# A change to a kernel

A Trainium2 kernel in raw Bass. Each change is traced through the code before it is run; then its result is given, and at the end why.

## The inputs

From the reference program:

~~~python
D_MODEL = 1024
BATCH = 1
SEQ = 128
DEPTH = 2
DEC_BATCH = 1
DEC_SEQ = 256
PAST_LEN = 128
GRID_W = 64
N_EVEN = (DEPTH + 1) // 2
N_ODD = DEPTH // 2
ROPE_THETA = 10000.0
Q_BLOCK = 128
EPS = 1e-6
DN_ALPHA = (2 * DEPTH) ** 0.25
DN_BETA = (8 * DEPTH) ** -0.25
H_A = 4
D_A = 64
H_B = 8
B_NOPE = 64
B_ROPE = 32
B_V = 64
B_QRANK = 256
B_KVRANK = 128
H_C = 8
G_C = 2
D_C = 64
H_D = 8
D_D = 64
NA_ROWS = 8
NA_COLS = 16
PEER_HEADS = 8
PEER_KEYS = 128
PEER_EXPERTS = PEER_KEYS * PEER_KEYS
PEER_DKEY = 256
PEER_TOPK = 16
PEER_CHUNK = 128
EVEN_SIZES = (H_A * 2 * D_A, H_A * 2 * D_A, H_A * 2 * D_A, B_QRANK, B_KVRANK, B_ROPE)
ODD_SIZES = (H_C * D_C, G_C * D_C, G_C * D_C, H_D * D_D, H_D * D_D, H_D * D_D)
EVEN_IN = 3 * H_A * 2 * D_A + B_QRANK + B_KVRANK + B_ROPE
ODD_IN = H_C * D_C + 2 * G_C * D_C + 3 * H_D * D_D
EVEN_MIX = H_A * 2 * D_A + H_B * B_V
ODD_MIX = H_C * D_C + H_D * D_D
kernel_name = 'hybrid_diffusion_prefix_step'
~~~

The reference program's inputs, by name, type and shape:

~~~text
x_prompt: float32 [1, 128, 1024]
x_sample: float32 [1, 256, 1024]
cache_a_k: float32 [1, 1, 128, 4, 2, 64]
cache_a_v: float32 [1, 1, 128, 4, 128]
cache_b_ckv: float32 [1, 1, 128, 128]
cache_b_kr: float32 [1, 1, 128, 32]
cache_c_k: float32 [1, 1, 128, 2, 64]
cache_c_v: float32 [1, 1, 128, 2, 64]
cache_d_k: float32 [1, 1, 128, 8, 64]
cache_d_v: float32 [1, 1, 128, 8, 64]
c: float32 [1, 1024]
c_ctx: float32 [1024]
w_mod: float32 [2, 1024, 6144]
b_mod: float32 [2, 6144]
ln1_g: float32 [2, 1024]
ln1_b: float32 [2, 1024]
ln2_g: float32 [2, 1024]
ln2_b: float32 [2, 1024]
ev_w_in: float32 [1, 1024, 1952]
ev_lam_q1: float32 [1, 64]
ev_lam_k1: float32 [1, 64]
ev_lam_q2: float32 [1, 64]
ev_lam_k2: float32 [1, 64]
ev_g_sub: float32 [1, 128]
ev_g_cq: float32 [1, 256]
ev_w_uq: float32 [1, 256, 768]
ev_g_ckv: float32 [1, 128]
ev_w_ukv: float32 [1, 128, 1024]
ev_w_out: float32 [1, 1024, 1024]
od_w_in: float32 [1, 1024, 2304]
od_g_qn: float32 [1, 64]
od_g_kn: float32 [1, 64]
od_rpb: float32 [1, 8, 15, 31]
od_w_out: float32 [1, 1024, 1024]
pk_w_q: float32 [2, 1024, 2048]
pk_k1: float32 [2, 128, 128]
pk_k2: float32 [2, 128, 128]
pk_u: float32 [2, 16384, 1024]
pk_v: float32 [2, 16384, 1024]
~~~

## The kernel

This version passes the check below. Parts that the changes do not touch are left out, as marked.

~~~python
from contextlib import ExitStack
import concourse.bass as bass
from concourse import mybir
F32 = mybir.dt.float32
U32 = mybir.dt.uint32
F32R = mybir.dt.float32r
F16 = mybir.dt.float16
ALU = mybir.AluOpType
ACT = mybir.ActivationFunctionType
AX = mybir.AxisListType
P = 128
D = 1024
KC = D // P
NT = 3
TOK = NT * P
LAYERS = 2
# ... lines 17 to 20 left out
RING = 4
# ... lines 22 to 24 left out
QUARTER = 32
PIECE = TOK // QUARTER
G_N = QUARTER * TOK
SPILL = 64
G_SCALE = 16384.0
IN_W = (1952, 2304)
# ... lines 31 to 33 left out
MOD_STAGES = {"mod_b": (4, 8), "mod_c": (12, 6), "mod_d": (18, 6)}
# ... lines 35 to 70 left out
Q_GL = 2 * G_N
Q_OA = Q_GL + 2 * TOK
OA_N = KEYS * PIECE // 2
OB_N = QUARTER * PIECE // 2
# ... lines 75 to 78 left out
ARENA = max(A_N, Q_IT + 2 * TOK)
A_GT, A_LN, A_DIAG, A_WORK = A_QT, A_KT, A_P, A_QT + 2 * D
Q_GT, Q_LN, Q_DIAG, Q_WORK = 3 * D, 5 * D, 7 * D, 8 * D
SIGNALS = {
    **dict.fromkeys(("h_turned",), [6, 6, 6, 6]),
# ... lines 84 to 90 stand in the diff
    **dict.fromkeys(("rows_ps",), [2, 2, 2, 2]),
    **dict.fromkeys(("g_ps", "g_ready", "oh_ready", "e2_ready", "gelu", "w_full", "w_hi", "w_ready"), [128, 128]),
    **dict.fromkeys(("s_ps", "qs_ready"), [16, 16]),
    **dict.fromkeys(("s_ready",), [12, 12]),
    **dict.fromkeys(("pr_evicted",), [12, 15]),
    **dict.fromkeys(("o_turned", "oT_hi", "oT_ready"), [6, 6]),
    **dict.fromkeys(("it_ready", "pick_ps"), [3, 3]),
    **dict.fromkeys(("picked", "tv_ready", "tv_exp"), [1, 1]),
}
def since(name, n):
    return sum(SIGNALS[name][:n])
def build(nc, a):
    ctx = ExitStack()
    with ctx:
        sems = {}
        def sem(name):
            if name not in sems:
                sems[name] = ctx.enter_context(nc.semaphore(name))
            return sems[name]
        def sb(name, n):
            return ctx.enter_context(nc.sbuf_tensor(name, [P, n], F32))
        ring = sb("ring", RING * 1024)
        arena = sb("arena", ARENA)
        X = sb("x", 3 * D)
        def sbr(name, n):
            return ctx.enter_context(nc.sbuf_tensor(name, [P, n], F32R))
        ring_hi, ring_lo = sbr("ring_hi", RING * 1024), sbr("ring_lo", RING * 1024)
# ... lines 118 to 120 left out
        const = sb("const", C_N)
        rows = sb("rows", R_N)
        mod = sb("mod", MODS * 2)
        bmod = sb("bmod", MODS)
        cT = sb("cT", 16)
        cs = sb("cs", 16)
# ... lines 127 to 132 stand in the diff
        rr = sb("rr", 24)
        lam = sb("lam", 6)
        ss = sb("ss", 32)
        ss2 = sb("ss2", 32)
        ps = ctx.enter_context(nc.psum_tensor("ps", [P, 8, 512], F32))
# ... lines 138 to 144 left out
        Xv = X[:, :].rearrange("p (t d) -> p t d", t=NT)
# ... lines 146 to 148 left out
        modv = mod[:, :].rearrange("p (c l j k) -> p l j k c", c=2, l=LAYERS, j=6)
        def gate_room(n):
            return ar(Q_GT if n % 2 else A_GT, 2 * D).rearrange("p (c d) -> p c d", c=2)
        def norm_room(n):
            return ar(Q_LN if n % 2 else A_LN, 2 * D)
        def diag_room(n, c):
            return work_room(n) if c == 0 else ar(Q_DIAG if n % 2 else A_DIAG, D)
        def work_room(n):
            return ar(Q_WORK if n % 2 else A_WORK, D)
        def f32(x):
            return x.bitcast(F32)
        slot = [ring[:, n * 1024:(n + 1) * 1024] for n in range(RING)]
        slot_hi = [ring_hi[:, n * 1024:(n + 1) * 1024] for n in range(RING)]
        slot_lo = [ring_lo[:, n * 1024:(n + 1) * 1024] for n in range(RING)]
        GL = ar(Q_GL, 2 * TOK).rearrange("p (s t) -> p s t", s=2)
# ... lines 164 to 186 left out
        for l in range(LAYERS):
            for stage, chunks in ((("in", l), 4 * -(-IN_W[l] // 512)),
                                  *((m, 4 * MOD_STAGES[m][1]) for m in (("mod_b", "mod_c"), ("mod_d",))[l]),
                                  (("out", l), 8), (("q", l), 16), (("uv", l), 2 * KEYS)):
                start[stage], size[stage] = total, chunks
                total += chunks
        def turn_of(c):
            return c // RING + 1
        def loaded(pos):
            return sem(f"slot_loaded{pos}")
        def mod_used(pos):
            return sem(f"mod_used{pos}")
        def hi_done(pos):
            return sem(f"slot_hi{pos}")
        def lo_done(pos):
            return sem(f"slot_lo{pos}")
        def used(pos):
            return sem(f"slot_used{pos}")
        ROUNDS = SPILL // 2
        COND = (0, 1, 1)
# ... lines 207 to 245 left out
        gl_dram = nc.dram_tensor("gelu_half", (SPILL, P, TOK), F32, kind="Internal").ap()
# ... lines 247 to 250 left out
        def _(sp):
            def load(pos, src, turn):
                sp.wait_ge(lo_done(pos), turn)
                sp.dma_start(slot[pos], src).then_inc(loaded(pos), 16)
            def stream(stage, src):
                for c in range(src.shape[0]):
                    g = start[stage] + c
                    if g < RING:
                        sp.wait_ge(mod_used(g), MOD_FIRST)
                        sp.dma_start(slot[g], src[c]).then_inc(loaded(g), 16)
                    else:
                        load(g % RING, src[c], g // RING)
            for g in range(MOD_FIRST):
                for s in range(RING):
                    if g:
                        sp.wait_ge(mod_used(s), g)
                    sp.dma_start(slot[s], a["w_mod"][g * RING + s]).then_inc(loaded(s), 16)
            for l in range(LAYERS):
                stream(("in", l), a[f"w_in{l}"])
                if l:
                    sp.wait_ge(sem("skew"), 16)
                    for r in range(4):
                        for h in range(8):
# ... lines 274 to 277 left out
                            sp.dma_start(dst, src).then_inc(sem("bias_in"), 16)
                for stage in (("mod_b", "mod_c"), ("mod_d",))[l]:
                    first, groups = MOD_STAGES[stage]
                    stream(stage, a["w_mod"][RING * first:RING * (first + groups)])
# ... lines 282 to 284 left out
                b0 = start["uv", l] // RING
                groups = SPILL // 4
                def store(i, s):
                    sp.wait_ge(sem("gelu"), i * 4 + (since("gelu", l) + s + 1))
                    sp.dma_start(gl_dram[i * 4 + s], GL[:, s % 2, :]).then_inc(sem(f"gl_stored{s % 2}"), 16)
                def fetch(i, s):
                    sp.wait_ge(sem("w_ready"), i * 4 + (since("w_ready", l) + s + 1))
                    sp.dma_start(GL[:, s % 2, :], gl_dram[i * 4 + (s + 2)]).then_inc(sem(f"gl_loaded{s % 2}"), 16)
                for c in range(8):
                    load(c % 4, u[c], b0 + c // 4)
                with sp.Fori(0, groups - 2) as i:
# ... lines 296 to 308 stand in the diff
                        load(s, v[i * 4 + (8 + s)], i + (b0 + groups + 2))
                for s, src in enumerate((u[SPILL], u[SPILL + 1], v[SPILL], u[SPILL + 2])):
                    fetch(groups - 2, s)
                    load(s, src, b0 + 2 * groups)
                for s in range(2):
                    fetch(groups - 1, s)
                load(0, v[SPILL + 1], b0 + 2 * groups + 1)
                with sp.Fori(1, ROUNDS - 1) as i:
                    load(1, u[i * 2 + (SPILL + 1)], i + (b0 + 2 * groups))
                    load(2, v[i * 2 + SPILL], i + (b0 + 2 * groups))
                    load(3, u[i * 2 + (SPILL + 2)], i + (b0 + 2 * groups))
                    load(0, v[i * 2 + (SPILL + 1)], i + (b0 + 2 * groups + 1))
                for pos, src in ((1, u[KEYS - 1]), (2, v[KEYS - 2]), (3, v[KEYS - 1])):
                    load(pos, src, b0 + 2 * groups + ROUNDS - 1)
        @block.gpsimd
        def _(pool):
# ... lines 325 to 329 left out
            pool.dma_start(Xv, a["x"].rearrange("(t p) d -> p t d", p=P)).then_inc(sem("x_in"), 16)
# ... lines 331 to 335 left out
            def split(first, last):
                def four(t):
                    for s in range(RING):
                        pool.wait_ge(hi_done(s), t + 1)
                        pool.tensor_tensor(slot_lo[s], slot[s], f32(slot_hi[s]), ALU.subtract
                                           ).then_inc(lo_done(s), 1)
                first, last = first // RING, min(last, total) // RING
                if last - first > 4:
                    with pool.Fori(first, last) as t:
                        four(t)
                else:
                    for t in range(first, last):
                        four(t)
            def ahead(stage, first=0, last=None):
                split(start[stage] + first + RING, start[stage] + (size[stage] if last is None else last) + RING)
            def features(n):
                for t in range(NT):
                    pool.wait_ge(sem("xhi_act"), since("xhi_act", n) + t + 1)
                    r = slice(P * t, P * t + P)
                    pool.tensor_tensor(xl[:, 4:8, r], HF[:, 4:8, r], f32(xh[:, 4:8, r]), ALU.subtract
                                       ).then_inc(sem("xlo_pool"), 1)
# ... lines 357 to 362 stand in the diff
                features(n)
                pool.dma_start(TAB, a["table"]).then_inc(sem("table_in"), 16)
                if l == 0:
                    pool.dma_start(CA[:, 0, :], a["cache_a_k"]).then_inc(sem("cache0"), 16)
# ... lines 367 to 374 left out
                ahead(("in", l))
# ... lines 376 to 391 left out
                for stage in (("mod_b", "mod_c"), ("mod_d",))[l]:
                    ahead(stage)
                pool.wait_ge(sem(f"state{l}"), 64)
                pool.wait_ge(sem("o_ready"), since("o_ready", n + 1) + 24)
# ... lines 396 to 402 stand in the diff
                ahead(("uv", l), 0, late)
# ... lines 404 to 409 stand in the diff
            pool.wait_ge(sem("y_out"), 16 * NT)
        @block.tensor
        def _(pe):
            mm = pe.matmul
            pe.wait_ge(sem("silu_ready"), 1)
            csv = cs[:, :].rearrange("p (k c) -> p k c", k=KC)
            def parts(out, x, y, first, last, check=False):
                mm(out, x[0], y[0], start=first, stop=False, skip_group_check=check)
                mm(out, x[0], y[1], start=False, stop=False, skip_group_check=check)
                return mm(out, x[1], y[0], start=False, stop=last, skip_group_check=check)
# ... lines 420 to 428 left out
            def mod_chunk(stage, n):
                g, q = MOD_STAGES[stage][0] + n // 4, n % 4
                c = start[stage] + n
                pe.wait_ge(lo_done(c % RING), turn_of(c))
                if q == 0:
                    pe.wait_ge(sem("mod_rows"), g - 1)
                for k in range(2):
                    x = cs_parts[:, 4 * (2 * q + k):4 * (2 * q + k) + P]
                    r = slice(512 * k, 512 * k + 512)
                    mm(ps[:, 6 + g % 2, :], x, slot_hi[c % RING][:, r], start=(q == 0 and k == 0), stop=False)
                    ins = mm(ps[:, 6 + g % 2, :], x, slot_lo[c % RING][:, r], start=False, stop=(q == 3 and k == 1))
                ins.then_inc(used(c % RING), 1)
# ... lines 441 to 450 left out
            def turn(name, src, first_wait):
                for t in range(NT):
                    first_wait(t)
                    for q in range(2):
                        for k in range(4):
                            ins = pe.transpose(ps[:, 2 * t + q, P * k:P * k + P], src(t, P * (4 * q + k)), ident)
                        ins.then_inc(sem(name), 1)
# ... lines 458 to 461 left out
            def project(stage, width, columns, between=None):
                groups = (width + 511) // 512
# ... lines 464 to 472 left out
                for g in range(groups):
# ... lines 474 to 477 left out
                    if g < groups - 1:
                        for q in range(4):
                            pe.wait_ge(lo_done((c + q) % RING), turn_of(c + q))
# ... lines 481 to 486 left out
                            ins.then_inc(used((c + q) % RING), 1)
                    else:
                        for t in range(NT):
                            bank_free(t)
                            for q in range(4):
                                if t == 0:
                                    pe.wait_ge(lo_done((c + q) % RING), turn_of(c + q))
                                ins = share(g, q, t)
                                if t == NT - 1:
                                    ins.then_inc(used((c + q) % RING), 1)
# ... lines 497 to 503 left out
            def columns_of(pos, out):
# ... lines 505 to 508 left out
                ins.then_inc(used(pos), 1)
# ... lines 510 to 589 left out
            def retrieve(l):
                pe.wait_ge(sem("keys_in"), 16 * (l + 1))
                for c in range(17):
                    if c < 16:
                        g = start["q", l] + c
                        pe.wait_ge(lo_done(g % RING), turn_of(g))
# ... lines 596 to 616 left out
            def experts(l):
                b0 = start["uv", l] // RING
                groups = SPILL // 4
                at = {name: since(name, l) for name in ("gelu", "w_ready", "g_ps", "g_ready", "oh_ready")}
                def build(p, bank, free):
                    pe.wait_ge(sem("oh_ready"), p + (at["oh_ready"] + 1))
                    if free is not None:
                        pe.wait_ge(sem("g_ready"), p + (at["g_ready"] + free))
# ... lines 625 to 632 left out
                def hidden(pos, turn, bank, gelus):
                    pe.wait_ge(lo_done(pos), turn)
# ... lines 635 to 637 left out
                def outer(pos, turn, odd, ready, first=False, last=False):
                    pe.wait_ge(lo_done(pos), turn)
# ... lines 640 to 646 left out
                    ins.then_inc(used(pos), 1)
# ... lines 648 to 661 left out
                pe.wait_ge(sem("g_ready"), at["g_ready"] + QUARTER)
                pe.wait_ge(sem("gelu"), at["gelu"] + SPILL)
                def four(i, first):
                    for s in range(4):
                        build(i * 4 + (QUARTER + s), 7, 0)
                        outer(s, i + (b0 + groups + 1), s % 2, i * 4 + (at["w_ready"] + s + 1), first and s == 0)
                four(0, True)
                with pe.Fori(1, groups) as i:
                    four(i, False)
                b1 = b0 + 2 * groups
                hidden(0, b1 + 1, 6, None)
                def step(i, s, piece, last=False, gates=None):
                    j = i * 2 + s
                    if not last:
                        hidden(1 + 2 * s, i + (b1 + 1), 6, j + (at["gelu"] + SPILL + 1))
                    if piece:
                        build(j + 3 * QUARTER, 7, 0)
                    if gates is not None:
                        if gates == 0:
                            pe.wait_ge(sem("g_ready"), at["g_ready"] + 4 * QUARTER)
# ... lines 682 to 684 left out
                    if last:
                        outer(3, i + (b1 + 1), s, j + (at["w_ready"] + SPILL + 1), last=True)
                    else:
                        outer((2 + 2 * s) % 4, i + (b1 + 1 + s), s, j + (at["w_ready"] + SPILL + 1))
                with pe.Fori(0, ROUNDS // 2) as i:
                    for s in range(2):
                        step(i, s, True)
                with pe.Fori(ROUNDS // 2, ROUNDS - 2) as i:
                    for s in range(2):
                        step(i, s, False)
                for i in (ROUNDS - 2, ROUNDS - 1):
                    for s in range(2):
                        step(i, s, False, i == ROUNDS - 1 and s == 1, 2 * (i - ROUNDS + 2) + s)
            pe.wait_ge(sem("const_in"), 16)
            for l in range(LAYERS):
                n = 2 * l
                turn("h_turned", lambda t, c: Xv[:, t, c:c + P], lambda t: pe.wait_ge(sem("x_in"), 16) if l == 0 else
                     pe.wait_ge(sem(f"x_ready{n}"), t + 1))
                if l == 0:
                    mod_columns(0)
                project(("in", l), IN_W[l], lambda t: wait_h(n, t))
                if l == 0:
                    for m in range(4):
                        mod_chunk("mod_b", m)
                pe.wait_ge(sem("pr_evicted"), since("pr_evicted", l + 1))
                pe.wait_ge(sem(f"prep{l}"), 1)
# ... lines 711 to 722 left out
                turn("o_turned", lambda t, c: out_rows(l, t, c, P), lambda t: pe.wait_ge(sem("sub_normed"), t + 1) if l == 0 else None)
                mod_columns(l + 1)
                for q in range(2):
                    gate(n, 0, q, 6 + q)
                def second_gate():
                    for q in range(2):
                        pe.wait_ge(sem("gt_evicted"), since("gt_evicted", n) + q + 1)
                        gate(n, 1, q, 6 + q)
                project(("out", l), D, lambda t: pe.wait_ge(sem("oT_ready"), since("oT_ready", l) + 2 * t + 2),
                        second_gate)
                turn("h_turned", lambda t, c: Xv[:, t, c:c + P], lambda t: pe.wait_ge(sem(f"x_ready{n + 1}"), t + 1))
                wait_h(n + 1)
                retrieve(l)
                experts(l)
        @block.scalar
        def _(act):
            fn = act.activation
            act.wait_ge(sem("cT_in"), 16)
            fn(cs[:, :], cT[:, :], ACT.Exp, scale=-1.0).then_inc(sem("silu_exp"), 1)
            def mod_rows(g, rows):
                if g:
                    act.wait_ge(sem("mod_out"), 16 * g)
                fn(MROW[0:rows, :], ps[0:rows, 6 + g % 2, :], ACT.Copy).then_inc(sem("mod_rows"), 1)
# ... lines 746 to 759 left out
            fn(lam[:, 2:4], lam[:, 0:2], ACT.Exp).then_inc(sem("lam_exp"), 1)
            def high(pos, turn):
                act.wait_ge(loaded(pos), turn * 16 + 16 * MOD_FIRST)
                fn(slot_hi[pos], slot[pos], ACT.Copy).then_inc(hi_done(pos), 1)
            def done(c):
                act.wait_ge(used(c % RING), turn_of(c))
                if c + RING < total:
                    high(c % RING, turn_of(c + RING))
            def mod_done(stage, n):
                done(start[stage] + n)
                if n % 4 == 3:
                    mod_rows(MOD_STAGES[stage][0] + n // 4, 4)
            for s in range(RING):
                high(s, 1)
            def features(n):
                l, w = n // 2, n % 2
                act.wait_ge(sem("mod_ready"), (1, 2, 2, 3)[n])
                if n:
                    act.wait_ge(sem(f"state{(n - 1) // 2}"), 64)
                for t in range(NT):
                    r = slice(P * t, P * t + P)
                    act.wait_ge(sem("h_turned"), since("h_turned", n) + 2 * t + 2)
                    for k in range(4):
                        ins = fn(HF[:, 4 + k, r], ps[:, 2 * t + 1, P * k:P * k + P], ACT.Identity,
                                 scale=modv[:, l, 3 * w + 1, 4 + k, COND[t]:COND[t] + 1],
                                 bias=modv[:, l, 3 * w, 4 + k, COND[t]:COND[t] + 1])
                    ins.then_inc(sem("h_act"), 1)
                    act.wait_ge(sem("h_act"), since("h_act", n) + t + 1)
                    fn(xh[:, 4:8, r], HF[:, 4:8, r], ACT.Copy).then_inc(sem("xhi_act"), 1)
            def gate_row(n, m, bank):
                act.wait_ge(sem("gt_ps"), since("gt_ps", n) + m + 1)
                fn(gate_room(n)[:, m // 2, 512 * (m % 2):512 * (m % 2) + 512], ps[:, bank, :], ACT.Copy
                   ).then_inc(sem("gt_evicted"), 1)
            def attention(l, g, mods=None):
                d, nk, kmap, scale = group(l, g)
                for n in range(1, 8 + nk, 2):
                    act.wait_ge(sem("qk_ps"), since("qk_ps", 2 * l + g) + n + 1)
                    if n < 8:
                        fn(QT[0:d, n, :], ps[0:d, 6 + n % 2, 0:TOK], ACT.Copy).then_inc(sem("qkT_act"), 1)
                    else:
                        fn(KT[0:d, n - 8, :], ps[0:d, 6 + n % 2, :], ACT.Copy).then_inc(sem("qkT_act"), 1)
                N = len(JOBS)
                biased = l == 1 and g == 1
                for i in range(N + 2):
# ... lines 804 to 813 left out
                    if i >= 2:
# ... lines 815 to 820 left out
                        fn(PT[:, m % 2, 0:kn], ps[:, 2 + m % 2, 0:kn], ACT.Copy).then_inc(sem("pT_ready"), 1)
                    if mods and 1 <= i <= N:
                        mod_done(mods[0], mods[1] + i - 1)
            def root(dst, src, scale, wait, done, pieces=1):
                act.wait_ge(sem(wait), pieces)
                fn(dst, src, ACT.Sqrt, scale=scale, bias=epsc).then_inc(sem(done), 1)
            def queries(l):
                for c in range(17):
                    if c < 16:
                        g = start["q", l] + c
                        act.wait_ge(used(g % RING), turn_of(g))
                        if c >= 2:
                            act.wait_ge(sem("s_ps"), since("s_ps", l) + c - 1)
                        fn(ar(Q_QS, 2 * TOK)[:, TOK * (c % 2):TOK * (c % 2) + TOK], ps[:, 6 + c % 2, 0:TOK],
                           ACT.Copy).then_inc(sem("qs_ready"), 1)
                        done(g)
                    if c >= 1 and c % 4 == 0:
                        cg = c // 4 - 1
                        act.wait_ge(sem("s_ps"), since("s_ps", l) + 4 * cg + 4)
                        for t in range(NT):
                            o = Q_S + t * 2048 + 512 * cg
                            fn(ar(o, 512), ps[:, t + 3 * (cg % 2), :], ACT.Copy
                               ).then_inc(sem("s_ready"), 1)
            def experts(l):
                b0 = start["uv", l] // RING
                groups = SPILL // 4
                b1 = b0 + 2 * groups
                at = {name: since(name, l) for name in ("gelu", "w_ready", "g_ps", "g_ready")}
                def gelu(pos, turn, bank, s):
                    act.wait_ge(used(pos), turn)
                    fn(GL[:, s, :], ps[:, bank, 0:TOK], ACT.Gelu).then_inc(sem("gelu"), 1)
                def part(p, bank, half, col):
                    act.wait_ge(sem("g_ps"), p + (at["g_ps"] + 1))
                    gv = ar(G_N * half, G_N).rearrange("p (e t) -> p e t", e=QUARTER)
                    fn(gv[:, :, bass.ds(col, PIECE)],
                       ps[:, bank, 0:PIECE * QUARTER].rearrange("p (t e) -> p e t", t=PIECE), ACT.Copy
                       ).then_inc(sem("g_ready"), 1)
                def early(i, s, piece=False, first=False):
                    if not first:
                        act.wait_ge(sem(f"gl_stored{s % 2}"), i * 32 + (16 * (s // 2) + 8 * SPILL * l))
# ... lines 861 to 870 left out
                fn(ar(Q_TV, 384), ar(Q_TV, 384), ACT.Exp).then_inc(sem("tv_exp"), 1)
# ... lines 872 to 882 left out
                for quarter in range(2):
                    if quarter:
                        act.wait_ge(sem("w_ready"), at["w_ready"] + QUARTER)
                    with act.Fori(quarter * groups // 2, (quarter + 1) * groups // 2) as i:
                        for s in range(4):
                            part(i * 4 + (QUARTER + s), 7, 1 - quarter,
                                 i * (4 * PIECE) + PIECE * (s - QUARTER * quarter))
                            act.wait_ge(used(s), i + (b0 + groups + 1))
                            high(s, i + (b0 + groups + 2))
                act.wait_ge(sem("w_ready"), at["w_ready"] + SPILL - 1)
                gelu(0, b1 + 1, 6, 0)
                high(0, b1 + 2)
                def step(i, s, piece, last=False, gates=None):
                    j = i * 2 + s
                    more = not (l == LAYERS - 1 and gates is not None)
                    if not last:
                        act.wait_ge(sem("w_ready"), j + (at["w_ready"] + SPILL))
# ... lines 900 to 902 left out
                    if piece:
                        part(j + 3 * QUARTER, 7, 1, i * (2 * PIECE) + PIECE * s)
                    if gates is not None:
                        gate_row(2 * l + 1, gates, 7)
                    pos = 3 if last else (2 + 2 * s) % 4
                    act.wait_ge(used(pos), i + (b1 + 1 + (0 if last else s)))
                    if more or gates < 1:
                        high(pos, i + (b1 + 2 + (0 if last else s)))
                act.wait_ge(sem("w_ready"), at["w_ready"] + 2 * QUARTER)
                with act.Fori(0, ROUNDS // 2) as i:
                    for s in range(2):
                        step(i, s, True)
                with act.Fori(ROUNDS // 2, ROUNDS - 2) as i:
                    for s in range(2):
                        step(i, s, False)
                for i in (ROUNDS - 2, ROUNDS - 1):
# ... lines 919 to 924 stand in the diff
                for g in range((IN_W[l] + 511) // 512):
                    w = min(512, IN_W[l] - 512 * g)
                    last = g == (IN_W[l] + 511) // 512 - 1
                    if not last:
                        for q in range(4):
                            done(start["in", l] + 4 * g + q)
                    for t in range(NT):
# ... lines 932 to 941 stand in the diff
                    root(ss2[:, 0:3], ss[:, 0:3], 1 / 256, "cq_ss", "cq_root")
                    root(ss2[:, 3:6], ss[:, 3:6], 1 / 128, "ckv_ss", "ckv_root")
                    for m in range(4):
                        mod_done("mod_b", m)
                    for k in range(2):
                        act.wait_ge(sem("c_ps"), k + 1)
                        fn(cqT[:, TOK * k:TOK * k + TOK], ps[:, k, 0:TOK], ACT.Copy).then_inc(sem("cT_ready"), 1)
                    act.wait_ge(sem("c_ps"), 3)
                    fn(ckvT[:, :], ps[:, 2, :], ACT.Copy).then_inc(sem("cT_ready"), 1)
                    m = 0
                    for t in range(NT):
                        for q in range(2):
                            act.wait_ge(sem("up_ps"), m + 1)
                            w = 512 - 256 * q
                            fn(QR[:, t, 512 * q:512 * q + w], ps[:, 4 + m % 4, 0:w], ACT.Copy
                               ).then_inc(sem("up_ready"), 1)
                            m += 1
                    for b in range(4):
                        for q in range(2):
                            act.wait_ge(sem("up_ps"), m + 1)
                            kv = ps[:, 4 + m % 4, :].rearrange("p (h j n) -> p h j n", h=4, j=2)
                            fn(KR[:, b, 4 * q:4 * q + 4, 0:64], kv[:, :, 0, :], ACT.Copy)
                            fn(VR[:, b, 256 * q:256 * q + 256].rearrange("p (h n) -> p h n", h=4), kv[:, :, 1, :],
# ... lines 965 to 974 left out
                for b in range(6):
                    act.wait_ge(sem("o_turned"), since("o_turned", l) + b + 1)
                    t, q = b // 2, b % 2
                    fn(xh[:, 4 * q:4 * q + 4, P * t:P * t + P], ps[:, b, :].rearrange("p (k n) -> p k n", k=4),
# ... lines 979 to 999 stand in the diff
            def link(ins):
                linked[0] += 1
                ins.then_inc(sem("dve_link"), 1)
                dve.wait_ge(sem("dve_link"), linked[0])
            tt, ts, stt = dve.tensor_tensor, dve.tensor_scalar, dve.scalar_tensor_tensor
            dve.memset(lam[:, 5:6], EPS).then_inc(sem("eps_set"), 1)
            dve.wait_ge(sem("silu_exp"), 1)
            link(ts(cs[:, :], cs[:, :], 1.0, None, ALU.add))
            link(dve.reciprocal(cs[:, :], cs[:, :]))
            tt(cs[:, :], cs[:, :], cT[:, :], ALU.mult).then_inc(sem("silu_ready"), 1)
# ... lines 1010 to 1015 left out
            link(tt(csp[:, :, 1, :], csv, f32(csp[:, :, 0, :]), ALU.subtract))
            dve.wait_ge(sem("small_in"), 48)
            for j in range(2):
                link(tt(ar(A_TMP + 64 * j, 64), lq(2 * j), lq(2 * j + 1), ALU.mult))
            dve.tensor_reduce(lam[:, 0:2], ar(A_TMP, 128).rearrange("p (j n) -> p j n", j=2), AX.X, ALU.add
                              ).then_inc(sem("lam_dots"), 1)
            def mod_columns(b):
# ... lines 1023 to 1025 left out
                link(tt(mv3[:, :, m0:m0 + m], ps[:, 7, 0:2 * m].rearrange("p (c m) -> p c m", c=2),
                        bmod[:, m0:m0 + m].unsqueeze(1).to_broadcast([P, 2, m]), ALU.add))
                for at in range(KC, MODS, 3 * KC):
                    if m0 <= at < m0 + m:
                        ins = ts(mv3[:, :, at:at + KC], mv3[:, :, at:at + KC], 1.0, None, ALU.add)
# ... lines 1031 to 1034 left out
            link(tt(lam[:, 4:5], lam[:, 3:4], lam[:, 2:3], ALU.subtract))
            link(ts(lam[:, 4:5], lam[:, 4:5], -LAM_INIT, None, ALU.add))
            link(ts(rows[:, R_SUB:R_SUB + 128], rows[:, R_SUB:R_SUB + 128], 1.0 - LAM_INIT, None, ALU.mult))
            def features(n):
                l, w = n // 2, n % 2
                if n:
                    dve.wait_ge(sem(f"state{(n - 1) // 2}"), 64)
                for t in range(NT):
                    r = slice(P * t, P * t + P)
                    dve.wait_ge(sem("h_turned"), since("h_turned", n) + 2 * t + 1)
                    for k in range(4):
                        ins = ts(HF[:, k, r], ps[:, 2 * t, P * k:P * k + P],
                                 modv[:, l, 3 * w + 1, k, COND[t]:COND[t] + 1],
                                 modv[:, l, 3 * w, k, COND[t]:COND[t] + 1], ALU.mult, ALU.add)
                    link(ins)
                    link(dve.tensor_copy(xh[:, 0:4, r], HF[:, 0:4, r]))
                    tt(xl[:, 0:4, r], HF[:, 0:4, r], f32(xh[:, 0:4, r]), ALU.subtract).then_inc(sem("xlo_dve"), 1)
            def diagonals(n):
                l, w = n // 2, n % 2
                for c in range(2):
                    tt(diag_room(n, c).rearrange("p (k n) -> p k n", k=KC),
                       ident.unsqueeze(1).to_broadcast([P, KC, P]),
                       modv[:, l, 3 * w + 2, :, c:c + 1].to_broadcast([P, KC, P]), ALU.mult
                       ).then_inc(sem("diag"), 1)
            def out_columns(l):
                for b in range(6):
# ... lines 1061 to 1063 left out
                    tt(xl[:, 4 * q:4 * q + 4, r], ps[:, b, :].rearrange("p (k n) -> p k n", k=4),
                       f32(xh[:, 4 * q:4 * q + 4, r]), ALU.subtract).then_inc(sem("oT_ready"), 1)
            def norm(n):
# ... lines 1067 to 1070 left out
                lnv = norm_room(n).rearrange("p (j d) -> p j d", j=2)
                def residual(t):
                    if n % 2:
                        dve.wait_ge(used(3), turn_of(start["uv", n // 2] + 2 * KEYS - 1))
                    else:
                        c = start["out", n // 2]
                        if t == 0:
                            dve.wait_ge(used((c + 3) % RING), turn_of(c + 3))
                        if t < NT - 1:
                            dve.wait_ge(sem("rows_ps"), since("rows_ps", n + 1) + t + 1)
                        else:
                            dve.wait_ge(used((c + 7) % RING), turn_of(c + 7))
                    for q in range(2):
                        ins = tt(tmp[:, 512 * q:512 * q + 512], ps[:, t + 3 * q, :],
                                 gtv[:, COND[t], 512 * q:512 * q + 512], ALU.mult)
                    link(ins)
                    link(stt(Xv[:, t, :], Xv[:, t, :], ALPHA, tmp, ALU.mult, ALU.add))
                    for q in range(2):
# ... lines 1089 to 1107 stand in the diff
                def over(v):
                    return v.unsqueeze(1).to_broadcast([P, heads, v.shape[-1]])
                tt(tmp[:, :, 0:half], x[:, :, half:2 * half], over(sinv[:, 0:half]), ALU.mult)
                link(tt(tmp[:, :, half:2 * half], x[:, :, 0:half], over(sinv[:, half:2 * half]), ALU.mult))
                link(tt(x, x, over(cosv), ALU.mult))
                ins = tt(x, x, tmp, ALU.add)
                if done:
                    ins.then_inc(sem(done), 1)
# ... lines 1116 to 1119 left out
            def prep0():
# ... lines 1121 to 1126 left out
                for at, w, off, r, name in ((1536, 256, 0, R_CQ, "cq"), (1792, 128, 3, R_CKV, "ckv")):
                    x = PR[:, :, at:at + w]
                    tmp = TMP[:, 0:3 * w].rearrange("p (t n) -> p t n", t=NT)
                    link(tt(tmp, x, x, ALU.mult))
                    dve.tensor_reduce(ss[:, off:off + 3], tmp, AX.X, ALU.add).then_inc(sem(f"{name}_ss"), 1)
                    dve.wait_ge(sem(f"{name}_ss"), 1)
                for at, w, off, r, name in ((1536, 256, 0, R_CQ, "cq"), (1792, 128, 3, R_CKV, "ckv")):
# ... lines 1134 to 1136 left out
                    link(tt(x, x, ss2[:, off:off + 3].unsqueeze(2).to_broadcast([P, NT, w]), ALU.mult))
                    tt(x, x, rows[:, r:r + w].unsqueeze(1).to_broadcast([P, NT, w]), ALU.mult
# ... lines 1139 to 1147 left out
            def prep1():
# ... lines 1149 to 1154 left out
                dve.tensor_reduce(sv, tmp, AX.X, ALU.add).then_inc(sem("c_ss"), 1)
# ... lines 1156 to 1171 left out
            def attention(l, g):
                d, nk, kmap, scale = group(l, g)
# ... lines 1174 to 1188 left out
                for i in range(N + 3):
# ... lines 1190 to 1210 left out
                    if m >= 0:
# ... lines 1212 to 1219 left out
                        if subtracted:
                            stt(dst, src, rr[:, m:m + 1], dst, ALU.mult, ALU.add).then_inc(sem("o_ready"), 1)
                        else:
                            ts(dst, src, rr[:, m:m + 1], None, ALU.mult).then_inc(sem("o_ready"), 1)
            def sub_norm():
                dve.wait_ge(sem("o_ready"), since("o_ready", 0) + 24)
                for t in range(NT):
# ... lines 1227 to 1229 left out
                    dve.tensor_reduce(ss[:, 4 * t:4 * t + 4], tmp, AX.X, ALU.add).then_inc(sem("sub_ss"), 1)
# ... lines 1231 to 1238 left out
            def retrieve(l):
# ... lines 1240 to 1298 left out
                tt(ar(Q_ID + 768, 384).rearrange("p (m n) -> p m n", n=TOPK), Tf,
                   ss2[:, 0:24].unsqueeze(2).to_broadcast([P, 24, TOPK]), ALU.mult).then_inc(sem("picked"), 1)
            def experts(l):
                b0 = start["uv", l] // RING
                groups = SPILL // 4
                b1 = b0 + 2 * groups
# ... lines 1305 to 1307 left out
                tt(IT16[:, 3, :], ar(Q_W32, TOK), IT16[:, 2, :], ALU.subtract).then_inc(sem("weights_split"), 1)
                dve.wait_ge(sem("weights_split"), l + 1)
                def one_hots(p, quarter, col, first=False):
# ... lines 1311 to 1313 left out
                    ob = ar(Q_OB, 2 * OB_N).bitcast(F16).rearrange("p (j e t) -> p j e t", j=2,
                                                                                      e=QUARTER)
                    e2 = ar(Q_E2, OB_N).bitcast(F16).rearrange("p (e t) -> p e t", e=QUARTER)
                    if not first:
                        dve.wait_ge(sem("oh_ready"), p + at["oh_ready"])
                    tt(e2, it(1, QUARTER), IOT[:, QUARTER * quarter:QUARTER * quarter + QUARTER, :], ALU.is_equal
# ... lines 1320 to 1322 left out
                    tt(oa, it(0, KEYS), IOT[:, :, :], ALU.is_equal)
                    dve.wait_ge(sem("e2_ready"), p + (at["e2_ready"] + 1))
                    tt(ob[:, 0], e2, it(2, QUARTER), ALU.mult)
                    tt(ob[:, 1], e2, it(3, QUARTER), ALU.mult).then_inc(sem("oh_ready"), 1)
                def product(e, s, odd, half, col, pos, turn):
                    w = GL[:, s, :]
                    stt(w, w, 1.0 / G_SCALE, ar(G_N * half, G_N)[:, bass.ds(col, TOK)], ALU.mult, ALU.mult
                        ).then_inc(sem("w_full"), 1)
                    dve.wait_ge(used(pos), turn)
# ... lines 1332 to 1334 left out
                    dve.wait_ge(sem("w_hi"), e + (at["w_hi"] + 1))
                    tt(lo, w, f32(hi), ALU.subtract).then_inc(sem("w_ready"), 1)
                for s in range(4):
                    one_hots(s, 0, PIECE * s, s == 0)
# ... lines 1339 to 1352 stand in the diff
                                    (s + 2) % 4, i + (b0 + groups + (s >= 2)))
                def step(i, s, quarter, col):
                    j = i * 2 + s
                    if quarter == 2:
                        one_hots(j + 3 * QUARTER, 3, i * (2 * PIECE) + PIECE * s)
                    dve.wait_ge(sem("gelu"), j + (at["gelu"] + SPILL + 1))
                    product(j + SPILL, s, s, quarter % 2, col, 2 - 2 * s, i + (b1 + s))
                for quarter in (2, 3):
                    dve.wait_ge(sem("g_ready"), since("g_ready", l) + (quarter + 1) * QUARTER)
                    if quarter == 3:
                        diagonals(2 * l + 1)
                    with dve.Fori((quarter - 2) * ROUNDS // 2, (quarter - 1) * ROUNDS // 2) as i:
                        for s in range(2):
                            step(i, s, quarter, i * (2 * TOK) + TOK * (s - QUARTER * (quarter - 2)))
            for l in range(LAYERS):
                n = 2 * l
                features(n)
# ... lines 1370 to 1380 left out
                features(n + 1)
                retrieve(l)
                experts(l)
# ... lines 1384 to 1463 left out
~~~

## The check

Each version is built for the chip and then run in the instruction-level simulator with its race detector on. The run must end, and the outputs must be finite and agree with the reference within bounds. A version can fail by a data race, a semaphore race, a deadlock, NaN or inf, wrong values, a read of memory that it has not written, or a refusal by the build. The simulator fills memory that was never written with NaN and refuses most reads of bytes that still belong to an earlier tile. The race detector takes semaphore waits and drains, with what follows from them, as order. Queue order serves between TensorE's matmuls and transposes, except in the row-tile case below; on another engine it does not order a compute instruction's write after an earlier compute instruction's read, whatever the distance. It also counts as data races, when nothing orders them, two engines on one PSUM bank and 32-partition quadrant, reads included; two matmuls from different row tiles of one tiling mode into one bank and quadrant; and two Pool instructions in which different Q7 cores both read or both write the same 16 partitions, the cores being counted from each operand's start partition. A wait on an engine's compute instruction covers its earlier compute instructions. Most reads of SBUF or PSUM bytes last written under another tensor's name are refused, padding included.

## Change 1, to the kernel above

~~~diff
--- before.py
+++ after.py
@@ -84,7 +84,7 @@
     **dict.fromkeys(("diag",), [2, 2, 2, 2]),
     **dict.fromkeys(("gt_ps", "gt_evicted"), [4, 4, 4, 4]),
     **dict.fromkeys(("h_act", "xhi_act", "xlo_dve", "xlo_pool"), [3, 3, 3, 3]),
-    **dict.fromkeys(("var", "std"), [3, 3, 3, 3]),
+    **dict.fromkeys(("var", "std", "factors", "centred", "scaled"), [3, 3, 3, 3]),
     **dict.fromkeys(("qk_ps",), [16, 16, 10, 16]),
     **dict.fromkeys(("qkT_dve", "qkT_act"), [8, 8, 5, 8]),
     **dict.fromkeys(("sc_ps", "p_ready", "pT_ready", "pT_ps", "o_ps", "o_ready", "mx"), [24, 24, 24, 24]),
@@ -127,6 +127,7 @@
         stat = sb("stat", 3 * 12)
         mv = sb("mv", 6)
         rstd = sb("rstd", 3)
+        nmean = sb("nmean", 3)
         nm = sb("nm", 24)
         nms = sb("nms", 24)
         rs = sb("rs", 24)
@@ -296,13 +297,16 @@
                     for s in range(4):
                         store(i, s)
                         load(s, u[i * 4 + (8 + s)], i + (b0 + 2))
-                with sp.Fori(groups - 2, groups) as i:
+                def first_fetch(s):
+                    sp.wait_ge(sem(f"gl_stored{s}"), 8 * SPILL * (l + 1))
+                    sp.dma_start(GL[:, s, :], gl_dram[s]).then_inc(sem(f"gl_loaded{s}"), 16)
+                for i in range(groups - 2, groups):
                     for s in range(4):
+                        if i == groups - 1 and s == 3:
+                            first_fetch(0)
                         store(i, s)
                         load(s, v[i * 4 + (8 + s - SPILL)], i + (b0 + 2))
-                for s in range(2):
-                    sp.wait_ge(sem(f"gl_stored{s}"), 8 * SPILL * (l + 1))
-                    sp.dma_start(GL[:, s, :], gl_dram[s]).then_inc(sem(f"gl_loaded{s}"), 16)
+                first_fetch(1)
                 with sp.Fori(0, groups - 2) as i:
                     for s in range(4):
                         fetch(i, s)
@@ -357,6 +361,11 @@
             def norm_rows(n):
                 pool.dma_start(norm_room(n), a["ln"][n:n + 1, :].rearrange("a n -> (a n)").partition_broadcast(P)
                                ).then_inc(sem("ln_in"), 16)
+            def norm_bias(n):
+                for t in range(NT - 1):
+                    pool.wait_ge(sem("scaled"), since("scaled", n) + t + 1)
+                    pool.tensor_tensor(Xv[:, t, :], Xv[:, t, :], norm_room(n)[:, D:2 * D], ALU.add
+                                       ).then_inc(sem(f"x_ready{n + 1}"), 1)
             split(0, RING)
             for l in range(LAYERS):
                 n = 2 * l
@@ -396,7 +405,9 @@
                 norm_rows(n)
                 pool.dma_start(ktab[:, :].rearrange("p (j n) -> p j n", j=2),
                                a["keys"][l]).then_inc(sem("keys_in"), 16)
-                ahead(("out", l))
+                ahead(("out", l), 0, 4)
+                norm_bias(n)
+                ahead(("out", l), 4)
                 features(n + 1)
                 ahead(("q", l))
                 late = 2 * SPILL + SPILL + 8
@@ -404,6 +415,7 @@
                 pool.wait_ge(sem("w_ready"), since("w_ready", l) + 3 * QUARTER)
                 norm_rows(n + 1)
                 ahead(("uv", l), late)
+                norm_bias(n + 1)
             for t in range(NT):
                 pool.wait_ge(sem("x_ready4"), t + 1)
                 store(a["y"][P * t:P * t + P, :], Xv[:, t, :], "y_out")
@@ -919,6 +931,14 @@
                     for s in range(2):
                         step(i, s, False, i == ROUNDS - 1 and s == 1, 2 * (i - ROUNDS + 2) + s)
             epsc = lam[:, 5:6]
+            def deviation(n, t):
+                act.wait_ge(sem("var"), since("var", n) + t + 1)
+                fn(rstd[:, t:t + 1], mv[:, 2 * t + 1:2 * t + 2], ACT.Sqrt, bias=epsc).then_inc(sem("std"), 1)
+            def normalize(n, t):
+                deviation(n, t)
+                act.wait_ge(sem("factors"), since("factors", n) + t + 1)
+                fn(Xv[:, t, :], Xv[:, t, :], ACT.Identity, scale=rstd[:, t:t + 1], bias=nmean[:, t:t + 1]
+                   ).then_inc(sem("centred"), 1)
             for l in range(LAYERS):
                 n = 2 * l
                 features(n)
@@ -932,10 +952,13 @@
                         if last and t < NT - 1:
                             act.wait_ge(sem("rows_ps"), since("rows_ps", n) + t + 1)
                         elif last:
-                            for q in range(4):
-                                done(start["in", l] + 4 * g + q)
+                            c = start["in", l] + 4 * g + 3
+                            act.wait_ge(used(c % RING), turn_of(c))
                         fn(PR[:, t, 512 * g:512 * g + w], ps[:, t + 3 * (g % 2), 0:w], ACT.Copy
                            ).then_inc(sem("pr_evicted"), 1)
+                    if last:
+                        for q in range(4):
+                            done(start["in", l] + 4 * g + q)
                     if l and g == 2:
                         root(ss2[:, 0:30], ss[:, 0:30], 1 / 64, "c_ss", "c_root")
                 if l == 0:
@@ -979,21 +1002,20 @@
                        ACT.Copy).then_inc(sem("oT_hi"), 1)
                 for m in range(2):
                     gate_row(n, m, 6 + m)
-                for c in range(8):
+                for c in range(4):
                     done(start["out", l] + c)
-                    if c == 3:
-                        for m in range(2):
-                            gate_row(n, 2 + m, 6 + m)
-                for w in range(2):
-                    m = n + w
-                    if w:
-                        features(m)
-                        queries(l)
-                        experts(l)
-                    for t in range(NT):
-                        act.wait_ge(sem("var"), since("var", m) + t + 1)
-                        fn(rstd[:, t:t + 1], mv[:, 2 * t + 1:2 * t + 2], ACT.Sqrt, bias=epsc
-                           ).then_inc(sem("std"), 1)
+                for m in range(2):
+                    gate_row(n, 2 + m, 6 + m)
+                for t in range(NT):
+                    if t == NT - 1:
+                        for c in range(4, 8):
+                            done(start["out", l] + c)
+                    normalize(n, t)
+                features(n + 1)
+                queries(l)
+                experts(l)
+                for t in range(NT):
+                    normalize(n + 1, t)
         @block.vector
         def _(dve):
             linked = [0]
@@ -1089,19 +1111,25 @@
                         ins = dve.bn_stats(stat[:, 12 * t + 6 * q:12 * t + 6 * q + 6], Xv[:, t, 512 * q:512 * q + 512])
                     link(ins)
                     dve.bn_aggr(mv[:, 2 * t:2 * t + 2], stat[:, 12 * t:12 * t + 12]).then_inc(sem("var"), 1)
-                def scaled(t):
+                def factors(t):
                     dve.wait_ge(sem("std"), since("std", n) + t + 1)
                     link(dve.reciprocal(rstd[:, t:t + 1], rstd[:, t:t + 1]))
-                    link(ts(Xv[:, t, :], Xv[:, t, :], mv[:, 2 * t:2 * t + 1], rstd[:, t:t + 1],
-                            ALU.subtract, ALU.mult))
-                    link(tt(Xv[:, t, :], Xv[:, t, :], lnv[:, 0, :], ALU.mult))
-                    tt(Xv[:, t, :], Xv[:, t, :], lnv[:, 1, :], ALU.add).then_inc(sem(f"x_ready{n + 1}"), 1)
+                    stt(nmean[:, t:t + 1], mv[:, 2 * t:2 * t + 1], -1.0, rstd[:, t:t + 1], ALU.mult, ALU.mult
+                        ).then_inc(sem("factors"), 1)
+                def gain(t):
+                    dve.wait_ge(sem("centred"), since("centred", n) + t + 1)
+                    tt(Xv[:, t, :], Xv[:, t, :], lnv[:, 0, :], ALU.mult).then_inc(sem("scaled"), 1)
                 residual(0)
+                factors(0)
                 residual(1)
-                scaled(0)
+                gain(0)
+                factors(1)
                 residual(2)
-                scaled(1)
-                scaled(2)
+                gain(1)
+                factors(2)
+                gain(2)
+                dve.wait_ge(sem("scaled"), since("scaled", n) + NT)
+                tt(Xv[:, 2, :], Xv[:, 2, :], lnv[:, 1, :], ALU.add).then_inc(sem(f"x_ready{n + 1}"), 1)
             TMP = ar(A_TMP, 2048)
             def rope(x, heads, half, cosv, sinv, done=None):
                 tmp = TMP[:, 0:heads * 2 * half].rearrange("p (h n) -> p h n", h=heads)
@@ -1339,14 +1367,13 @@
                 with dve.Fori(1, groups // 2) as i:
                     for s in range(4):
                         one_hots(i * 4 + s, 0, i * (4 * PIECE) + PIECE * s)
-                dve.wait_ge(sem("g_ready"), since("g_ready", l) + QUARTER)
                 for quarter in range(2):
-                    if quarter:
-                        dve.wait_ge(sem("g_ready"), since("g_ready", l) + 2 * QUARTER)
                     with dve.Fori(quarter * groups // 2, (quarter + 1) * groups // 2) as i:
                         for s in range(4):
                             one_hots(i * 4 + (QUARTER + s), quarter + 1,
                                      i * (4 * PIECE) + PIECE * (s - QUARTER * quarter))
+                            if s == 0:
+                                dve.wait_ge(sem("g_ready"), since("g_ready", l) + (quarter + 1) * QUARTER)
                             dve.wait_ge(sem(f"gl_loaded{s % 2}"), i * 32 + (16 * (s // 2 + 1) + 8 * SPILL * l))
                             product(i * 4 + s, s % 2, s % 2, quarter,
                                     i * (4 * TOK) + TOK * (s - QUARTER * quarter),
~~~

### Trace

1. The diff, in order.
 - `SIGNALS`: three names added ("factors", "centred", "scaled"), 3 per norm.
 - `nmean = sb("nmean", 3)`: 12 bytes per partition before padding.
 - SP: the last two spill groups are unrolled. `first_fetch(0)` moves ahead of the last store and `first_fetch(1)` follows it. Touches GL, gl_stored*, gl_loaded*.
 - Pool: new `norm_bias(n)` adds the LN bias to X tiles 0 and 1 and increments `x_ready{n+1}`. `ahead(("out", l))` is cut in two around it.
 - ScalarE: `deviation` and `normalize`; the last projection group's `done` calls come after its evictions; `done` for out chunks 4..7 moves to t = 2.
 - VectorE norm: `scaled(t)` becomes `factors` and `gain`, with the bias of tile 2 left on VectorE.
 - VectorE experts: the `g_ready` waits move behind the first `one_hots` of each quarter.

2. SP, first fetch. Does `first_fetch(0)` overwrite GL slot 0 before it has been stored? SPILL = 64 and groups = 16. At i = 15, s = 3, the stores with s even number 32 in the layer, worth 32·16 = 512. The wait is `8 * SPILL * (l + 1)` = 512 for l = 0 and 1024 for l = 1. Only the full count passes, so every slot 0 store has landed. The last spilled gelu in slot 0 is number 62; number 63 uses slot 1. The store at s = 3 reads slot 1, and `first_fetch(1)` waits for it. The load indices are unchanged: i = 14, s = 0 gives v[0]; i = 15, s = 3 gives v[7]. This closes.

3. VectorE, experts. Can a product read G before it is complete? For quarter 0, i = 0, s = 0, `one_hots(32)` comes first, then the wait for `since + 32`, then `product(0, …, half 0)`. For quarter 1, i = 8, `one_hots(64)` is followed by a wait for 64 and then product 32 on half 1. Every product still follows the wait. The one-hot buffers begin at `Q_OA = Q_GL + 2 * TOK`, above the two G halves, so writing one earlier does not touch G. Its protection against TensorE's reads lies in lines left out, which already serve the run-ahead trips p = 4 to 31.

 Can the move stall? TensorE's `build(63)` stands before `outer(31)`, and ScalarE's part 63 needs no product beyond 31, so `g_ready` reaches 64 without product 32. No cycle appears.

4. ScalarE, PR eviction. For the last group at t = 2 the wait is `used` of chunk 4g+3, the last increment of that group, which TensorE attaches to its last q at t = NT-1. One TensorE increment covers the earlier matmuls, since the Trainium skill's TensorE page says matmuls complete in program order. The `done` calls come after and release later chunks only; the group's own four chunks were cast earlier, so nothing waits on the delayed calls. This closes.

5. Deadlock through the out stage. `ahead(("out", l), 0, 4)` splits out chunks 4..7. ScalarE has cast them through `done(out 0..3)`. TensorE can then finish the out projection, so `used(c+7)` arrives and residual(2) runs. VectorE's order is residual 0, factors 0, residual 1, gain 0, factors 1, residual 2, gain 1, factors 2, gain 2. ScalarE's order is normalize 0, normalize 1, `done(4..7)`, normalize 2. `done(4..7)` needs the first query chunks loaded, which need `lo_done` of out 4..7, already given before `norm_bias`. Pool waits for scaled 1 and 2, which need neither `done(4..7)` nor query splits. No cycle is visible.

6. The chain for one tile, n = 0, t = 0. VectorE increments var; ScalarE writes `rstd` and increments std. VectorE inverts it under `link`, writes `nmean` and increments factors; this column of `nmean` is written before ScalarE reads it as bias. ScalarE rewrites X and increments centred; VectorE multiplies and increments scaled. Each handover carries a semaphore, each with one incrementing engine, counts 1, 2, 3. Operands are SBUF fp32, and Pool touches no PSUM. Pool's read of the bias row follows VectorE's read of the gain row, with the `ln_in` wait presumably among the omitted lines 1067 to 1070.

7. The last semaphore, `x_ready{n+1}`. Who increments it now? Pool, for t = 0 and 1: `.then_inc(sem(f"x_ready{n + 1}"), 1)` after `pool.wait_ge(sem("scaled"), since("scaled", n) + t + 1)`. VectorE, for t = 2: the same increment after `dve.wait_ge(sem("scaled"), since("scaled", n) + NT)`. Formerly VectorE made all three in order.

 The reader is TensorE: `pe.wait_ge(sem(f"x_ready{n + 1}"), t + 1)`, then transposes of `Xv[:, t, …]`. Value 1 must mean tile 0 and value 2 tile 1. Does anything make VectorE's increment follow Pool's two? VectorE's add waits for scaled 3, which comes from its own gain(2). That rests on centred 3, from ScalarE, and factors 3, from VectorE. Neither engine waits on anything that Pool does after `norm_bias` starts. The Pool work they do depend on (the splits of out 4..7) precedes it. So with Pool late, the first increment can be VectorE's: TensorE passes value 1 and reads X tile 0 while Pool still adds to it. The overview page of the Trainium skill says that engines run in parallel and synchronize only through semaphores, so a likely time order does not close this.

8. Could a usual run hide it? Pool's add of tile 1 may well finish before VectorE gets through factors 2, ScalarE's pass, gain 2 and its add, so the values would probably be right. The check counts order and not timing: the waits at 1 and 2 can be met by different, unordered increments. The first place is `x_ready1`, in layer 0's second `turn("h_turned", …)`. The same pattern recurs for n = 1, 2 and 3. For n = 3, Pool waits on x_ready4 itself after its own two adds, yet values 1 and 2 there can likewise be met by VectorE's increment.

9. Weighing. Steps 2 to 6 leave no failure on the printed lines. Step 7 leaves one semaphore with two unordered incrementing engines and waits on partial counts. The consequence, a read of X tile 0 or 1 against Pool's write, is a data race, but it arises through the ambiguous wait, which is met first. The forecast is a semaphore race on `x_ready1`, with a data race on X as the next likeliest report.

Verdict before the run: it fails with a semaphore race (chance of passing: 6 in 100).

### Result

The version failed with a semaphore race.

~~~text
SemaphoreRace: DVE (I-11656) increments semaphore 140:x_ready1 from 2 to 3 and is not ordered after PE (I-2969)'s wait for it >= 1, which can be met by Pool (I-1132) (incremented it to 1) and also by this update: on hardware the wait may pass after either.
~~~

## Trying a fix

Step 7 found it: Pool (I-1132) should supply value 1 of semaphore 140, `x_ready1`, yet DVE's (I-11656) unordered increment can also meet PE's (I-2969) wait. VectorE's increment must follow both of Pool's. One wait inside `norm` mends all four norms and adds no semaphore.

~~~diff
--- before.py
+++ after.py
@@ -1130,4 +1130,5 @@
                 gain(2)
                 dve.wait_ge(sem("scaled"), since("scaled", n) + NT)
+                dve.wait_ge(sem(f"x_ready{n + 1}"), NT - 1)
                 tt(Xv[:, 2, :], Xv[:, 2, :], lnv[:, 1, :], ALU.add).then_inc(sem(f"x_ready{n + 1}"), 1)
             TMP = ar(A_TMP, 2048)
~~~

VectorE's wait for 2 can be met only by Pool's two adds, so its own increment follows those that TensorE's waits at 1 and 2 count. Pool needs only scaled 1 and 2, issued before this wait, and ring splits that precede `norm_bias`, so no cycle appears. The wait also orders Pool's bias reads before later arena writes by VectorE. What remains is a second fault hidden in left-out lines, such as the one-hot buffers' protection. Chance of passing: 86 in 100.

The patched version passed the check.

The run confirms the forecast: with `dve.wait_ge(sem(f"x_ready{n + 1}"), NT - 1)` ahead of the tile 2 add, the check passes, though the patched version was not run on a chip. This cures the fault. It orders a little more than the increment: VectorE's last add, not only its increment, now waits for both of Pool's adds. The suspected fault in the left-out one-hot lines, a guess, did not appear.

## Why change 1 failed

The rule is in the message: a wait for a count is a race when an update that is ordered neither after the wait nor after the increments it counted can also meet it. Before the change VectorE made all three increments of each norm in its own program order, so a count named a tile.

A chip can be harmed too: the Trainium skill's overview says engines run in parallel and synchronize only through semaphores. A late Pool would let TensorE transpose X tile 0 before its bias; how often is not run.

The trace in hindsight. The trace's forecast was right. Step 7 decided it, by asking who raises the semaphore and finding that VectorE's path rests on nothing Pool does once `norm_bias` has started; step 8 named the semaphore and the turn that the message reports.

Step 4 is false in "nothing waits on the delayed calls": `done` runs `high`, whose `hi_done` Pool awaits in `four(t)`. The evictions of that last group do not depend on it.

Step 3 leaned on left-out lines for the one-hot buffers, and step 6 guessed the `ln_in` wait ("presumably"). The patched version keeps both places and the SP reordering, so those doubts settle for the check. The data race on X that step 9 names as next likeliest goes with the same repair: the count that TensorE awaits once more names its tile. No run tested the other norms alone.

To carry over. When part of a per-tile loop moves to another engine, list every engine that still increments the per-tile semaphore; if a wait on a partial count can be met by an increment of another engine that nothing orders after the wait or after the intended one, the count no longer names a tile.
